# A change to a kernel

A Trainium2 kernel in Tile for eight cores. Each change is traced through the code before it is run; then its result is given, and at the end why.

## The inputs

From the reference program:

~~~python
D_MODEL = 1024
BATCH = 1
SEQ = 256
DEPTH = 2
GRID_W = 64
CTX_LEN = 256
D_FF = 2816
H_RET = 4
RET_DV = D_MODEL // H_RET
RET_DK = RET_DV // 2
RET_CHUNK = 128
H_DIFF = 8
DIFF_DV = D_MODEL // H_DIFF
DIFF_DH = DIFF_DV // 2
Q_BLOCK = 128
ROPE_BASE = 10000.0
RET_DECAY_EXP0 = 5.0
EPS = 1e-6
N_MOD = 9
SPLIT_SIZES = (H_RET * RET_DK, H_RET * RET_DK, H_RET * RET_DV, H_RET * RET_DV,
               H_DIFF * 2 * DIFF_DH, H_DIFF * 2 * DIFF_DH, H_DIFF * DIFF_DV, 2 * D_MODEL)
SPLIT_POINTS = tuple(int(v) for v in np.cumsum(SPLIT_SIZES)[:-1])
IN_WIDTH = int(sum(SPLIT_SIZES))
kernel_name = "hybrid_retention_diffattn_dit_block"
_drawn_inputs = setup_float32
def setup_float32(seed: int = 0) -> dict:
    key = jax.random.key(0)
    ks = jax.random.split(key, 15)
    f32 = jnp.float32
    nrm = lambda k, shape, s: s * jax.random.normal(k, shape, f32)
    decay0 = jnp.log(2.0 ** (RET_DECAY_EXP0 + jnp.arange(H_RET, dtype=f32)) - 1.0)
    return {
        "x": nrm(ks[0], (BATCH, SEQ, D_MODEL), 1.0),
        "c": nrm(ks[1], (BATCH, D_MODEL), 1.0),
        "ctx": nrm(ks[2], (BATCH, CTX_LEN, D_MODEL), 1.0),
        "c_ctx": nrm(ks[3], (D_MODEL,), 1.0),
        "w_ada": nrm(ks[4], (DEPTH, D_MODEL, N_MOD * D_MODEL), D_MODEL ** -0.5),
        "b_ada": nrm(ks[5], (DEPTH, N_MOD * D_MODEL), 0.02),
        "norm_w": 1.0 + nrm(ks[6], (DEPTH, 6, D_MODEL), 0.02),
        "ffn_w_in": nrm(ks[7], (DEPTH, 2, D_MODEL, 2 * D_FF), D_MODEL ** -0.5),
        "ffn_w_out": nrm(ks[8], (DEPTH, 2, D_FF, D_MODEL), D_FF ** -0.5),
        "w_in": nrm(ks[9], (DEPTH, D_MODEL, IN_WIDTH), D_MODEL ** -0.5),
        "w_out": nrm(ks[10], (DEPTH, D_MODEL, D_MODEL), D_MODEL ** -0.5),
        "ret_decay_logit": decay0[None, None, :] + nrm(ks[11], (DEPTH, 2, H_RET), 0.1),
        "ret_gn_w": 1.0 + nrm(ks[12], (DEPTH, H_RET * RET_DV), 0.02),
        "diff_lambda": nrm(ks[13], (DEPTH, 4, DIFF_DH), 0.1),
        "diff_subln_w": 1.0 + nrm(ks[14], (DEPTH, DIFF_DV), 0.02),
    }
def setup_float32(seed=0):
    import zlib
    import numpy as np
    out = dict(_drawn_inputs(seed))
    spreads = {}
    factors = {'ret_gn_w': 5.383, 'diff_lambda': 3.055, 'diff_subln_w': 4.861}
    for name, (base, spread) in spreads.items():
        noise = np.random.default_rng([zlib.crc32(name.encode()), seed]).standard_normal(out[name].shape)
        drawn = base * np.exp(spread * noise) if base else spread * noise
        out[name] = jnp.asarray(drawn.astype(out[name].dtype))
    for name, factor in factors.items():
        out[name] = (out[name] * factor).astype(out[name].dtype)
    return out
def setup_inputs():
    return {k: jnp.asarray(v).astype(jnp.bfloat16) for k, v in setup_float32(0).items()}
~~~

## The kernel

This version passes the check below.

~~~python
import bisect
import contextlib
import math
import numpy as np
import ml_dtypes
import concourse.bass as bass
from concourse import mybir
BF = mybir.dt.bfloat16
F32 = mybir.dt.float32
I32 = mybir.dt.int32
ACT = mybir.ActivationFunctionType
OP = mybir.AluOpType
AX = mybir.AxisListType
G8 = [list(range(8))]
EPS = 1e-6
RC2, RCA, RCB = 0.37551552, -3.3344152, 4.9974213
MAGIC = float(0x5F3759DF)
D = 1024
NCT = 8
T = 256
DFF = 2816
FT = (0, 128, 224)
AX8 = ("core_a", "core_b", "hbm")
def input_shard_spec():
    return {
        "x": (None, AX8, None),
        "ctx": (None, AX8, None),
        "c": (None, AX8),
        "c_ctx": (AX8,),
        "w_ada": (None, AX8, None),
        "ffn_w_out": (None, None, AX8, None),
        "w_out": (None, AX8, None),
    }
NTAB = 1024 + 512
NID = 704
def _pos():
    i = np.arange(128)
    return np.stack([(i // 16) * 32 + t * 16 + i % 16 for t in range(2)])
def _const_table():
    tab = np.zeros((128, NTAB), np.float64)
    p = np.arange(128)
    for t in range(2):
        pos = _pos()[t]
        ang = pos[None, :] * (10000.0 ** (-(p % 64) / 64.0))[:, None]
        rc = (p // 32) % 2
        pos2 = np.where(rc[:, None] == 0, pos[None, :] // 64, pos[None, :] % 64)
        ang2 = pos2 * (10000.0 ** (-(p % 16) / 16.0))[:, None]
        for k, a in enumerate((ang, ang2)):
            tab[:, t * 256 + k * 128:t * 256 + (k + 1) * 128] = np.cos(a)
            tab[:, 512 + t * 256 + k * 128:512 + t * 256 + (k + 1) * 128] = np.sin(a)
        for st in range(2):
            tab[:, 1024 + t * 256 + st * 128:1024 + t * 256 + (st + 1) * 128] = pos[None, :] - _pos()[st][:, None]
    return tab.astype(ml_dtypes.bfloat16)
def _ident_table():
    tab = np.zeros((128, NID), np.float64)
    tab[:, 0:128] = np.eye(128)
    tab[:, 128:256] = 1.0 / D
    tab[:, 512:576] = 1.0
    hi = float(np.float64(EPS).astype(ml_dtypes.bfloat16))
    tab[0, 384:512], tab[1, 384:512] = hi, EPS - hi
    for m in range(128):
        first = (m // 16) % 2 == 0
        tab[m + 16 if first else m - 16, 256 + m] = -1.0 if first else 1.0
        tab[(m + 64) % 128, 576 + m] = -1.0 if m < 64 else 1.0
    return tab.astype(ml_dtypes.bfloat16)
class _Nm:
    def __init__(self, name):
        self.name = name
class _PAP:
    def __init__(self, vt, ap, chain):
        self.vt, self.real, self.chain = vt, ap, chain
        self.tensor = _Nm(vt)
    def _do(self, m, a, k):
        return _PAP(self.vt, getattr(self.real, m)(*a, **k), self.chain + ((m, a, k),))
    def __getitem__(self, idx):
        return self._do("__getitem__", (idx,), {})
    def __getattr__(self, m):
        if m in ("rearrange", "unsqueeze", "broadcast_to", "bitcast"):
            return lambda *a, **k: self._do(m, a, k)
        return getattr(self.real, m)
    def on(self, base):
        for m, a, k in self.chain:
            base = getattr(base, m)(*a, **k)
        return base
class _Eng:
    def __init__(self, rec, real, name):
        self._r, self._e, self._n = rec, real, name
    def __getattr__(self, m):
        f = getattr(self._e, m)
        return lambda *a, **k: self._r.add(self._n, f, m, a, k)
def _is_ap(x):
    return hasattr(x, "tensor") and hasattr(x, "shape")
def _n(x):
    return int(np.prod(list(x.shape)[1:])) if len(x.shape) > 1 else 1
def _psum(x):
    return x.space == bass.MemoryType.PSUM
def _region(a):
    if isinstance(a, _PAP):
        return 0, 128, 1
    ps, pn = a.ap[0]
    ps = max(ps, 1)
    p0, off = divmod(a.offset, ps)
    m = 1
    for st, n in sorted(a.ap[1:]):
        if st == 0 or n == 1:
            continue
        if m == (1 << st) - 1 or (st == 1 and m == 1):
            m = (1 << (st * n)) - 1
        else:
            m = sum(m << (st * i) for i in range(n))
    return p0, p0 + pn, m << off
def _hit(a, b):
    return a[0] < b[1] and b[0] < a[1] and (a[2] & b[2]) != 0
class _Rec:
    LAT = {"PE": 200, "DVE": 150, "ACT": 155, "POOL": 0, "SP": 0, "GP": 200}
    def __init__(self):
        self.ops, self.hist, self.slots, self.first, self.gone = [], {}, {}, {}, set()
        self.prio, self.nvt, self.uses, self.banks = 1, 0, {}, []
    def tile(self, pool, bufs, shape, dt, tag=None, name=None):
        t = pool.tile(shape, dt, tag=tag or name, name=name)
        key = (id(pool), tag or name)
        seq = self.slots.setdefault(key, [])
        nm = t[:].tensor.name
        if len(seq) >= bufs:
            self.first[nm] = seq[-bufs]
        seq.append(nm)
        return t
    def psum(self, shape, dt=F32):
        nm = f"vb{self.nvt}"
        self.nvt += 1
        n = int(np.prod(shape[1:]))
        ap = _PAP(nm, self.banks[0][:], ())
        if dt == BF:
            ap = ap.bitcast(BF)
        ap = ap[0:shape[0], 0:n]
        if len(shape) == 3:
            ap = ap.rearrange("p (a b) -> p a b", a=shape[1])
        self.uses[nm] = 0
        return ap
    def add(self, eng, f, m, args, kw, reads=None, writes=None, dur=None, done=None, dma=0, lead=0):
        if reads is None:
            out = kw.get("out", args[0] if args else None)
            writes = [out] + ([kw["accum_out"]] if kw.get("accum_out") is not None else [])
            rest = list(args[(0 if "out" in kw else 1):]) + [v for k, v in kw.items() if k not in ("out", "accum_out")]
            reads = [a for a in rest if _is_ap(a)]
        if dur is None:
            dur = self.cost(eng, m, writes[0], reads, kw)
        i = len(self.ops)
        deps = set()
        vts = {a.tensor.name for a in list(reads) + list(writes) if isinstance(a, _PAP)}
        for v in vts:
            self.uses[v] += 1
        sp = eng == "SP"
        regs = [(a.tensor.name, _region(a)) for a in reads], [(a.tensor.name, _region(a)) for a in writes]
        for nm, r in regs[0]:
            assert nm not in self.gone, nm
            deps.update(j for j, w, q in self.hist.get(nm, ()) if w and _hit(r, q))
        for nm, r in regs[1]:
            h = self.hist.get(nm)
            if nm in self.first:
                self.gone.add(self.first[nm])
            if nm in self.first:
                deps.update(j for j, _, _ in self.hist.get(self.first[nm], ()))
            deps.update(j for j, _, q in (h or ()) if _hit(r, q) or (eng == "PE" and self.ops[j]["e"] == "PE"))
        for nm, r in regs[0]:
            self.hist.setdefault(nm, []).append((i, False, r))
        for nm, r in regs[1]:
            self.hist.setdefault(nm, []).append((i, True, r))
        self.ops.append(dict(vts=vts, pr=(self.prio, i), e=eng, f=f, m=m, a=args, k=kw, d=dur, done=done if done is not None else dur, deps=deps, dma=dma, lead=lead,
                             n=max(1, _n(kw["rhs"]) if "rhs" in kw else int(reads[0].shape[0]) if eng == "PE" else 1),
                             rows=int(reads[0].shape[0]) if eng == "PE" else 0,
                             w=writes[0].tensor.name))
        return i
    @staticmethod
    def cost(eng, m, out, reads, kw):
        n = _n(out)
        if eng == "PE":
            n = _n(kw["rhs"]) if "rhs" in kw else int(reads[0].shape[0])
            return max(n, 32) / 1.95
        n = max([n] + [_n(r) for r in reads])
        if eng == "ACT":
            return 51 + n / 1.2 + (0 if _psum(reads[0]) else 43) + (186 if kw.get("accum_out") is not None else 0)
        if eng == "DVE":
            sb = not any(_psum(r) for r in reads if _n(r) > 1) and not _psum(out)
            two = sb and all(mybir.dt.size(r.dtype) == 2 for r in reads + [out] if _n(r) > 1)
            if m in ("tensor_mul", "tensor_add", "tensor_sub", "tensor_tensor"):
                n = n / 2 if two else n
            elif m in ("tensor_scalar", "tensor_copy"):
                n = n / 4 if two else (n / 2 if sb else n)
            elif m == "reciprocal":
                n = 8 * n
            return 69 + n / 0.96
        return 300
    def emit(self, tc):
        ops = self.ops
        n = len(ops)
        succ = [[] for _ in range(n)]
        for i, o in enumerate(ops):
            for j in o["deps"]:
                succ[j].append(i)
        left = [len(o["deps"]) for o in ops]
        fin = [0.0] * n
        base = [300.0] * n
        free = dict.fromkeys(self.LAT, 300.0)
        dma = 0.0
        TICK, OFF, ENTRY = 8192 / 2.4, 8500.0, 3060
        cols = {}
        def clock(t):
            k = int((t + OFF) // TICK)
            if cols.get(k - 1, 0) < ENTRY:
                return 1.2
            return 2.4 if cols.get(k - 2, 0) < ENTRY else 1.95
        where, uses, last = {}, dict(self.uses), {}
        pset = {int(v[2:]) for o in ops if o["pr"][0] > 0 for v in o["vts"]}
        pend = sorted(pset)
        avail = {b: 0.0 for b in range(len(self.banks))}
        sp_next = [i for i, o in enumerate(ops) if o["e"] == "SP"]
        spp = 0
        ready = {i for i in range(n) if left[i] == 0}
        order = []
        while ready:
            m, cand = 1e18, []
            for i in ready:
                o = ops[i]
                if o["e"] == "SP" and i != sp_next[spp]:
                    continue
                est = max(free[o["e"]], base[i])
                new = [v for v in o["vts"] if v not in where]
                if new:
                    if o["pr"][0] > 0:
                        v = int(new[0][2:])
                        if len(avail) <= 1 + min(3, bisect.bisect_left(pend, v)):
                            continue
                    elif not avail:
                        continue
                    est = max(est, min(avail.values()))
                if "paced" in o:
                    est = max(est, dma - o["lead"] - 300)
                m = min(m, est)
                cand.append((est, i))
            est, i = min((c for c in cand if c[0] <= m + 30), key=lambda c: ops[c[1]]["pr"])
            o = ops[i]
            e = o["e"]
            for v in o["vts"]:
                if v not in where:
                    where[v] = min(avail, key=lambda q: avail[q])
                    del avail[where[v]]
                    if int(v[2:]) in pset:
                        pend.remove(int(v[2:]))
            if e == "PE":
                o["d"] = o["done"] = max(o["n"] / clock(est) + 2, 16 if clock(est) > 2 else 27)
                k = int((est + OFF) // TICK)
                cols[k] = cols.get(k, 0) + o["n"] * o["rows"] / 128
            if o["dma"]:
                st = max(est + o["lead"], dma + (750 if o.get("comm") == "rs" else 0))
                dma = st + o["dma"]
                fin[i] = max(est + o["done"], dma + (900 if e == "SP" else 250))
            else:
                fin[i] = est + o["done"]
            free[e] = est + o["d"]
            for v in o["vts"]:
                uses[v] -= 1
                last[v] = max(last.get(v, 0), fin[i] + self.LAT[e])
                if uses[v] == 0:
                    avail[where[v]] = last[v]
            if e == "SP":
                spp += 1
            o["t"] = est
            order.append(i)
            ready.discard(i)
            for j in succ[i]:
                p = ops[j]
                same = p["e"] == e
                lat = 0 if same and e in ("PE", "POOL", "SP") and not o["dma"] else self.LAT[e]
                base[j] = max(base[j], fin[i] + lat)
                left[j] -= 1
                if left[j] == 0:
                    ready.add(j)
        assert len(order) == n
        order.sort(key=lambda i: ops[i]["t"])
        done = sorted((fin[i], i) for i in order if ops[i]["e"] in ("PE", "DVE", "ACT"))
        for i in order:
            if "paced" in ops[i]:
                k = bisect.bisect_left(done, (ops[i]["t"], 0)) - 1
                if k >= 0 and done[k][0] > ops[i]["t"] - 2500:
                    ops[i]["gate"] = done[k][1]
        where_at = {i: k for k, i in enumerate(order)}
        groups = []
        for i in order:
            if "comm" in ops[i]:
                free_by = [j for j in ops[i]["deps"] if ops[j]["w"] != ops[i]["src"].tensor.name]
                if (ops[i]["comm"] == "ag" and groups and len(groups[-1]) < 3
                        and all(where_at[j] < where_at[groups[-1][0]] for j in free_by)):
                    groups[-1].append(i)
                else:
                    groups.append([i])
        head = {g[0]: (n, g) for n, g in enumerate(groups)}
        stack, cc, slot = contextlib.ExitStack(), None, {}
        def sub(x):
            return x.on(self.banks[where[x.vt]][:]) if isinstance(x, _PAP) else x
        for i in order:
            o = ops[i]
            if "comm" not in o:
                o["ins"] = o["f"](*[sub(x) for x in o["a"]], **{k: sub(v) for k, v in o["k"].items()})
                continue
            if i in head:
                stack.close()
                gn, g = head[i]
                cc = stack.enter_context(tc.collective(
                    replica_groups=G8, sems=len(g), stream=f"g{gn % 4}", shared_outs=[ops[j]["dst"] for j in g],
                    shared_ins=[ops[j]["src"] for j in g if ops[j]["comm"] == "rs"]))
                slot = dict(zip(g, cc.sems))
            rs = o["comm"] == "rs"
            kw = dict(reduce=o["pat"], op=OP.add) if rs else dict(repeat=o["pat"])
            inc = cc.remote_dma_broadcast_einops(o["dst"], o["src"], remote_sem=slot[i], **kw)
            cc.wait_inc(slot[i], inc, acquire=[o["dst"]], acquire_for_writing=[o["src"]] if rs else [])
        stack.close()
        return max(fin)
def kernel(tc, ins, outs):
    nc = tc.nc
    R = _Rec()
    V, S, PE = _Eng(R, nc.vector, "DVE"), _Eng(R, nc.scalar, "ACT"), _Eng(R, nc.tensor, "PE")
    GP = _Eng(R, nc.gpsimd, "POOL")
    with contextlib.ExitStack() as es:
        BUFS = {"wp": 1, "cp": 1, "ap": 2, "qp": 1, "mp": 1, "sp": 1}
        pools = {n: es.enter_context(tc.tile_pool(name=n, bufs=b)) for n, b in BUFS.items()}
        pp = es.enter_context(tc.tile_pool(name="ps", bufs=1, space=bass.MemoryType.PSUM))
        R.banks = [pp.tile([128, 512], F32, name=f"bank{i}") for i in range(8)]
        class _Pool:
            def __init__(self, n):
                self.n = n
            def tile(self, shape, dt, tag=None, name=None):
                return R.tile(pools[self.n], BUFS[self.n], shape, dt, tag=tag, name=name)
        wp, cp, ap, qp, mp, sp = (_Pool(n) for n in ("wp", "cp", "ap", "qp", "mp", "sp"))
        psum = R.psum
        def nbytes(x):
            return int(np.prod(list(x.shape))) * mybir.dt.size(x.dtype)
        idd = nc.inline_tensor(_ident_table(), name="identtab")
        tabd = nc.inline_tensor(_const_table(), name="consttab")
        idt = cp.tile([128, NID], BF, name="idt")
        tab = cp.tile([128, NTAB], BF, name="tab")
        xin = cp.tile([32, 2, D], BF, name="xin")
        cin = cp.tile([128, 2], BF, name="cin")
        adaA = wp.tile([128, 2048], BF, name="adaA")
        rows = cp.tile([96, 3, 128], BF, name="rows")
        def early(q, out, in_):
            R.add("SP", lambda: q.dma_start(out=out, in_=in_), "dma", (), {}, reads=[], writes=[out],
                  dur=200, done=1900, dma=max(100, nbytes(out) / 330), lead=1000)
        A, Q = nc.scalar, nc.sync
        early(Q, cin[:, 0:1], ins["c"].rearrange("o k -> k o"))
        early(A, cin[:, 1:2], ins["c_ctx"][:].unsqueeze(1))
        early(Q, adaA[:, 0:1024], ins["w_ada"][0][:, 0:1024])
        early(A, adaA[:, 1024:2048], ins["w_ada"][0][:, 1024:2048])
        early(Q, xin[:, 1, :], ins["ctx"][0])
        early(Q, idt[:], idd[:, :])
        early(Q, xin[:, 0, :], ins["x"][0])
        early(Q, rows[:, 0, :], ins["norm_w"].rearrange("l n (c p) -> (l n c) p", p=128))
        early(Q, rows[0:72, 1:3, :], ins["b_ada"].rearrange("l (j p) -> j l p", p=128))
        pid = nc.sync.partition_id()
        ident, onesd, rotm, rotr = idt[:, 0:128], idt[:, 128:256], idt[:, 256:384], idt[:, 576:704]
        epsr, one2 = idt[0:2, 384:512], idt[0:2, 512:544]
        adas, wins, wouts, mixw, mixo = {}, {}, {}, {}, {}
        def load(out, in_, eff=1.0):
            def emit():
                i = nc.sync.dma_start(out=out, in_=in_)
                g = R.ops[k].get("gate")
                if g is not None:
                    tc.add_manual_dep(i.ins, R.ops[g]["ins"].ins.name,
                                      mybir.DependencyInfo(mybir.DependencyClass.Sync, mybir.DependencyReason.DATA),
                                      reason="pace")
                return i
            k = R.add("SP", emit, "dma", (), {}, reads=[], writes=[out], dur=450, done=2100,
                      dma=max(100, eff * nbytes(out) / 330), lead=1030)
            R.ops[k]["paced"] = True
        def load_ada(l):
            t = wp.tile([128, 9216], BF, tag="ada", name=f"ada{l}")
            lo = 2048 if l == 0 else 0
            n = (9216 - lo) // 1024
            for i in range(n):
                a = lo + i * 1024
                load(t[:, a:a + 1024], ins["w_ada"][l][:, a:a + 1024])
            adas[l] = t
        def load_ffn_in(l, i):
            t = wp.tile([128, 8, 704], BF, tag=f"fi{(2 * l + i) % 3}", name=f"fi{l}{i}")
            src = ins["ffn_w_in"][l, i].rearrange("(k p) c -> p k c", p=128)
            for k in range(0, 8, 4):
                for h in range(2):
                    load(t[:, k:k + 4, h * 352:(h + 1) * 352],
                         src[:, k:k + 4, bass.ds(pid * 352 + h * DFF, 352)])
            wins[l, i] = t
        def load_ffn_out(l, i):
            t = wp.tile([128, 3, D], BF, tag=f"fo{(2 * l + i) % 3}", name=f"fo{l}{i}")
            src = ins["ffn_w_out"][l, i]
            load(t[:, 0:2, :], src[0:256, :].rearrange("(k p) c -> p k c", p=128))
            load(t[32:128, 2, :], src[256:352, :])
            V.memset(t[0:32, 2, :], 0.0)
            wouts[l, i] = t
        hd = pid // 2
        odd = pid % 2
        def load_mix(l):
            t = wp.tile([128, 8, 1280], BF, tag="mw", name=f"mw{l}")
            src = ins["w_in"][l].rearrange("(k p) c -> p k c", p=128)
            offs = [hd * 128, hd * 128 + 512, pid * 128 + 3072, pid * 128 + 4096,
                    pid * 128 + 1024, None, pid * 128 + 5120, pid * 128 + 2048,
                    pid * 128 + 6144, pid * 128 + 7168]
            offs[5] = hd * 256 + (1 - odd) * 128 + 1024
            for j in [0, 1, 2, 3, 4, 5, 6, 7, 8, 9]:
                for k in (0, 4):
                    load(t[:, k:k + 4, j * 128:(j + 1) * 128], src[:, k:k + 4, bass.ds(offs[j], 128)], 2.0)
            mixw[l] = t
            o = wp.tile([128, D], BF, name=f"mo{l}")
            load(o[:], ins["w_out"][l])
            mixo[l] = o
        load_ffn_in(0, 0)
        load_ffn_out(0, 0)
        load_ada(0)
        dl = cp.tile([128, 2, 2], BF, name="dl")
        lamv = cp.tile([128, 2, 4, 64], BF, name="lamv")
        wg = cp.tile([128, 2, 2, 128], BF, name="wg")
        for l in range(2):
            load(dl[:, l, :], ins["ret_decay_logit"][l][:, bass.ds(hd, 1)]
                 .rearrange("a b -> b a").partition_broadcast(128))
            load(lamv[:, l, :, :], ins["diff_lambda"][l].unsqueeze(0).partition_broadcast(128))
            load(wg[:, l, 0, :], ins["ret_gn_w"][l:l + 1, bass.ds(pid * 128, 128)].partition_broadcast(128))
            load(wg[:, l, 1, :], ins["diff_subln_w"][l:l + 1, :].partition_broadcast(128))
        load(tab[:], tabd[:, :])
        load_mix(0)
        load_ffn_in(0, 1)
        load_ffn_out(0, 1)
        cos4 = tab[:, 0:512].rearrange("p (t k q) -> p t k q", t=2, k=2)
        sin4 = tab[:, 512:1024].rearrange("p (t k q) -> p t k q", t=2, k=2)
        def tr(in_, pp, ff):
            t = psum([ff, pp], BF)
            PE.transpose(t[:], in_, ident[0:pp, 0:pp])
            return t
        th0 = cp.tile([128, 2], F32, name="th0")
        S.activation(th0[:], cin[:], ACT.Tanh, scale=0.5)
        sc = cp.tile([128, 2], F32, name="sc")
        V.scalar_tensor_tensor(sc[:], th0[:], 1.0, cin[:], op0=OP.add, op1=OP.mult)
        scb = cp.tile([128, 2], BF, name="scb")
        V.tensor_scalar(scb[:], sc[:], 0.5, None, op0=OP.mult)
        nwT = cp.tile([128, 2, 6, 8], F32, name="nwT")
        pt = tr(rows[0:96, 0, :], 96, 128)
        V.tensor_copy(nwT[:].rearrange("p l n c -> p (l n c)"), pt[:])
        baT = cp.tile([128, 2, 72], F32, name="baT")
        for l in range(2):
            pt = tr(rows[0:72, 1 + l, :], 72, 128)
            V.tensor_copy(baT[:, l, :], pt[:])
        mod = {}
        for l in range(2):
            mod[l] = cp.tile([128, 72, 2], F32, name=f"mod{l}")
        def ada(l, lo, hi, wt):
            n = hi - lo
            ps = psum([128, n, 2])
            for j in range(n):
                PE.matmul(ps[:, j, :], lhsT=wt[:, (lo + j) * 128:(lo + j + 1) * 128], rhs=scb[:],
                          start=True, stop=True)
            part = qp.tile([128, n, 2], F32, tag="adp", name="adp")
            S.copy(part[:], ps[:])
            allp = qp.tile([128, 8, n, 2], F32, tag="adall", name="adall")
            gather(allp[:], part[:], "R p j s -> S p R j s")
            V.tensor_reduce(mod[l][:, lo:hi, :], allp[:].rearrange("p r j s -> p j s r"), axis=AX.X, op=OP.add)
            V.tensor_tensor(mod[l][:, lo:hi, :], mod[l][:, lo:hi, :],
                            baT[:, l, lo:hi].unsqueeze(2).broadcast_to([128, n, 2]), op=OP.add)
        def comm(kind, dst, src, pat, **model):
            k = R.add("POOL", None, kind, (), {}, reads=[src], writes=[dst], **model)
            R.ops[k].update(comm=kind, dst=dst, src=src, pat=pat)
        def gather(dst, src, pat):
            comm("ag", dst, src, pat, dur=100, done=1370 + nbytes(dst) / 360, lead=400, dma=max(300, nbytes(dst) / 360))
        def scatter(dst, src):
            comm("rs", dst, src, "R p S f -> S p f", dur=800, done=1390 + nbytes(src) / 180, lead=1170, dma=nbytes(src) / 180)
        coef = {}
        BC = [128, 8, 16]
        def coef_ab(l, b, streams=(1, 0)):
            tmp = sp.tile([128, 8, 2], F32, tag="ctmp", name="ctmp")
            m = mod[l]
            V.scalar_tensor_tensor(tmp[:], m[:, (3 * b + 1) * 8:(3 * b + 2) * 8, :], 1.0,
                                   nwT[:, l, 2 * b, :].unsqueeze(2).broadcast_to([128, 8, 2]), op0=OP.add, op1=OP.mult)
            for s in streams:
                A = ap.tile(BC, BF, tag=f"coA{s}", name="co")
                S.mul(A[:], tmp[:, :, s].unsqueeze(2).broadcast_to(BC), RC2)
                B = ap.tile(BC, BF, tag=f"coB{s}", name="co")
                S.copy(B[:], m[:, 24 * b:24 * b + 8, s].unsqueeze(2).broadcast_to(BC))
                coef["A", l, b, s], coef["B", l, b, s] = A, B
        def coef_g(l, b, streams=(1, 0)):
            tmp = sp.tile([128, 8, 2], F32, tag="ctmp", name="ctmp")
            V.scalar_tensor_tensor(tmp[:], mod[l][:, (3 * b + 2) * 8:(3 * b + 3) * 8, :], (RC2 if b == 1 else 0.5 * RC2),
                                   nwT[:, l, 2 * b + 1, :].unsqueeze(2).broadcast_to([128, 8, 2]),
                                   op0=OP.mult, op1=OP.mult)
            for s in streams:
                Gt = ap.tile(BC, BF, tag=f"coG{s}", name="co")
                S.copy(Gt[:], tmp[:, :, s].unsqueeze(2).broadcast_to(BC))
                coef["G", l, b, s] = Gt
        xres = {}
        def load_res(s):
            pt = psum([128, 8, 32], BF)
            for c in range(8):
                PE.transpose(pt[:, c, :], xin[:, s, c * 128:(c + 1) * 128], ident[0:32, 0:32])
            for t in range(2):
                xt = cp.tile(BC, F32, name=f"xr{s}{t}")
                V.tensor_copy(xt[:], pt[:, :, t * 16:(t + 1) * 16])
                xres[s, t] = xt
        def rsq(v, n, tag, dt):
            y0 = sp.tile([128, n], F32, tag=f"ny{tag}", name="ny")
            V.tensor_scalar(y0[:].bitcast(I32), v.bitcast(I32), -0.5, MAGIC, op0=OP.mult, op1=OP.add)
            a = sp.tile([128, n], F32, tag=f"na{tag}", name="na")
            V.tensor_mul(a[:], y0[:], y0[:])
            w = sp.tile([128, n], F32, tag=f"nw{tag}", name="nw")
            V.tensor_mul(w[:], a[:], v)
            p = sp.tile([128, n], F32, tag=f"np{tag}", name="np")
            V.scalar_tensor_tensor(p[:], w[:], RCA, w[:], op0=OP.add, op1=OP.mult)
            r = sp.tile([128, n], dt, tag=f"nr{tag}", name="nr")
            V.scalar_tensor_tensor(r[:], p[:], RCB, y0[:], op0=OP.add, op1=OP.mult)
            return r
        def rstd_of(src, h):
            sq = sp.tile(BC, BF, tag=f"sq{h}", name="sq")
            S.activation(sq[:], src, ACT.Square)
            v = psum([128, 16])
            for c in range(8):
                PE.matmul(v[:], lhsT=onesd, rhs=sq[:, c, :], start=(c == 0), stop=False)
            PE.matmul(v[:], lhsT=epsr, rhs=one2[:, 0:16], start=False, stop=True)
            return rsq(v[:], 16, h, BF)[:].unsqueeze(1).broadcast_to(BC)
        def post(l, b, h, y):
            z = sp.tile(BC, BF, tag=f"z{h}", name="z")
            V.tensor_mul(z[:], y, coef["G", l, b, h[0]][:])
            r = rstd_of(y, h)
            u = sp.tile(BC, BF, tag=f"u{h}", name="u")
            V.tensor_mul(u[:], z[:], r)
            xt = xres[h]
            V.tensor_add(xt[:], xt[:], u[:])
        def pre(l, b, h):
            xt = xres[h]
            r = rstd_of(xt[:], h)
            xa = sp.tile(BC, BF, tag=f"xa{h}", name="xa")
            V.tensor_mul(xa[:], xt[:], coef["A", l, b, h[0]][:])
            h1 = sp.tile(BC, BF, tag=f"h1{h}", name="h1")
            V.tensor_mul(h1[:], xa[:], r)
            hh = sp.tile(BC, BF, tag=f"h{h}", name="h")
            V.tensor_add(hh[:], h1[:], coef["B", l, b, h[0]][:])
            hT = qp.tile([128, 8, 8, 16], BF, tag=f"hT{h}", name="hT")
            gather(hT[:], hh[:], "R p c t -> S p R c t")
            return hT
        def out_proj(h, nk, wt, rhs, scale):
            src = qp.tile([128, 8, 8, 16], BF, tag=f"src{h}", name="src")
            for cc in range(2):
                ps = psum([128, 4, 128])
                for c2 in range(4):
                    for i in range(nk):
                        PE.matmul(ps[:, c2, :], lhsT=wt(i, cc * 4 + c2), rhs=rhs(i), start=(i == 0), stop=(i == nk - 1))
                S.mul(src[:, :, cc * 4:cc * 4 + 4, :].rearrange("p r c t -> p c r t"),
                      ps[:].rearrange("p c (r t) -> p c r t", t=16), scale)
            y = ap.tile(BC, BF, tag=f"y{h}", name="y")
            scatter(y[:].rearrange("p c t -> p (c t)"), src[:].rearrange("p r c t -> p r (c t)"))
            return y[:]
        def ffn(l, i, h, hT):
            w, wo = wins[l, i], wouts[l, i]
            hid = sp.tile([128, 3, 128], BF, tag=f"hid{h}", name="hid")
            ps = [psum([128, 3, 128]), psum([128, 3, 128])]
            for half in range(2):
                for j, f0 in enumerate(FT):
                    for k in range(8):
                        PE.matmul(ps[half][:, j, :], lhsT=w[:, k, half * 352 + f0:half * 352 + f0 + 128],
                                  rhs=hT[:, :, k, :], start=(k == 0), stop=(k == 7))
            th = sp.tile([128, 3, 128], BF, tag=f"th{h[0]}", name="th")
            S.activation(th[:], ps[0][:], ACT.Tanh, scale=0.5)
            u = sp.tile([128, 3, 128], BF, tag=f"hu{h[0]}", name="hu")
            V.scalar_tensor_tensor(u[:], th[:], 1.0, ps[0][:], op0=OP.add, op1=OP.mult)
            V.tensor_mul(hid[:], u[:], ps[1][:])
            return out_proj(h, 3, lambda i2, c: wo[:, i2, c * 128:(c + 1) * 128], lambda i2: hid[:, i2, :], 0.5)
        P_, kv, hCs, Us, Ps = {}, {}, {}, {}, {}
        def proj(l, h, hT, full):
            s, t = h
            w = mixw[l]
            hC = qp.tile([128, 8, 128], BF, tag=f"hC{h}", name="hC")
            V.tensor_copy(hC[:].rearrange("p c (r t) -> p c r t", t=16), hT[:].rearrange("p r c t -> p c r t"))
            hCs[h] = hC
            if t == 0:
                kv[s] = (qp.tile([128, 4, 2, 128], BF, tag=f"qk{s}", name="qk"),
                         qp.tile([128, 2, 384], BF, tag=f"v{s}", name="vt"))
            qk, vt = kv[s]
            kinds = (0, 1, 2, 3) if full else (1, 3)
            ps = psum([128, len(kinds), 128])
            for n, c in enumerate(kinds):
                for k in range(8):
                    PE.matmul(ps[:, n, :], lhsT=w[:, k, c * 128:(c + 1) * 128], rhs=hC[:, k, :],
                              start=(k == 0), stop=(k == 7))
            if s == 0:
                raw = mp.tile([128, 4, 128], BF, tag="raw", name="raw")
                S.copy(raw[:], ps[:])
                pr = psum([128, 4, 128])
                PE.matmul(pr[:, 0:2, :], lhsT=rotr, rhs=raw[:, 0:2, :], start=True, stop=True)
                PE.matmul(pr[:, 2:4, :], lhsT=rotm, rhs=raw[:, 2:4, :], start=True, stop=True)
                t1 = mp.tile([128, 4, 128], BF, tag="t1", name="t1")
                t2 = mp.tile([128, 4, 128], BF, tag="t2", name="t2")
                B4 = [128, 2, 2, 128]
                def v4(x):
                    return x.rearrange("p (a b) q -> p a b q", a=2)
                V.tensor_mul(v4(t1[:]), v4(raw[:]), cos4[:, t].unsqueeze(2).broadcast_to(B4))
                V.tensor_mul(v4(t2[:]), v4(pr[:]), sin4[:, t].unsqueeze(2).broadcast_to(B4))
                V.tensor_add(qk[:, :, t, :], t1[:], t2[:])
            elif full:
                S.copy(qk[:, :, t, :], ps[:])
            else:
                S.copy(qk[:, 1::2, t, :], ps[:])
            pv = psum([128, 384])
            for k in range(8):
                PE.matmul(pv[:], lhsT=hC[:, k, :], rhs=w[:, k, 512:896], start=(k == 0), stop=(k == 7))
            S.copy(vt[:, t, :], pv[:])
        def gates(l, h):
            w, hC = mixw[l], hCs[h]
            pg = psum([128, 384])
            for k in range(8):
                PE.matmul(pg[:], lhsT=hC[:, k, :], rhs=w[:, k, 896:1280], start=(k == 0), stop=(k == 7))
            U = mp.tile([128, 2, 128], BF, tag=f"U{h}", name="U")
            th = mp.tile([128, 384], BF, tag=f"gth{h}", name="gth")
            S.activation(th[:], pg[:], ACT.Tanh, scale=0.5)
            u1 = mp.tile([128, 128], BF, tag=f"gu{h}", name="gu")
            V.scalar_tensor_tensor(u1[:], th[:, 0:128], 1.0, pg[:, 0:128], op0=OP.add, op1=OP.mult)
            u2 = mp.tile([128, 128], BF, tag=f"gu2{h}", name="gu2")
            V.scalar_tensor_tensor(u2[:], th[:, 128:256], 1.0, u1[:], op0=OP.add, op1=OP.mult)
            V.tensor_mul(U[:, 0, :], u2[:], P_["wgs"][:, l, 0, :])
            V.scalar_tensor_tensor(U[:, 1, :], th[:, 256:384], 1.0, P_["wgs"][:, l, 1, :], op0=OP.add, op1=OP.mult)
            Us[h] = U
        def scores(l, h):
            s, t = h
            src = [1, 0] if s == 0 else [1]
            ns = len(src)
            qk = kv[s][0]
            Z = sp.tile([128, 2], F32, tag=f"Z{h}", name="Z")
            Ps[h] = [Z]
            for c in range(2):
                ps = psum([128, ns * 256])
                for g, q in enumerate(src):
                    PE.matmul(ps[:, g * 256:(g + 1) * 256], lhsT=qk[64 * c:64 * c + 64, 2, t, :],
                              rhs=kv[q][0][64 * c:64 * c + 64, 3, :, :], start=True, stop=True)
                nm = sp.tile([128, 1], F32, tag=f"nm{h}{c}", name="nm")
                V.reduce_max(nm[:], ps[:], axis=AX.X, negate=True)
                p = qp.tile([128, ns * 256], BF, tag=f"P{h}{c}", name="P")
                S.activation(p[:], ps[:], ACT.Exp, bias=nm[:], accum_out=Z[:, c:c + 1])
                Ps[h].append(p)
        def attn(l, h):
            s, t = h
            src = [1, 0] if s == 0 else [1]
            ns = len(src)
            qk = kv[s][0]
            ps = psum([128, 2 * ns, 128])
            for g, q in enumerate(src):
                for st in range(2):
                    PE.matmul(ps[:, 2 * g + st, :], lhsT=kv[q][0][:, 1, st, :], rhs=qk[:, 0, t, :], start=True, stop=True)
            ST = qp.tile([128, 2 * ns, 128], BF, tag=f"ST{h}", name="ST")
            M = P_["M"][l]
            V.tensor_mul(ST[:], ps[:], M[:, t, 4 - 2 * ns:4, :] if s == 1 else M[:, t])
            py = psum([128, 256])
            for st in range(2 * ns):
                PE.matmul(py[:], lhsT=ST[:, st, :], rhs=kv[src[st // 2]][1][:, st % 2, 0:256],
                          start=(st == 0), stop=(st == 2 * ns - 1))
            mv = sp.tile([128, 3], F32, tag=f"mv{h}", name="mv")
            ysb = mp.tile([128, 128], F32, tag=f"ysb{h}", name="ysb")
            bs = sp.tile([128, 6], F32, tag=f"bs{h}", name="bs")
            V.bn_stats(bs[:], py[:])
            V.bn_aggr(mv[:, 0:2], bs[:])
            S.copy(ysb[:], py[:, 0:128])
            Z, P = Ps[h][0], Ps[h][1:]
            rz = sp.tile([128, 2], F32, tag=f"rz{h}", name="rz")
            V.reciprocal(rz[:], Z[:])
            V.tensor_mul(rz[:, 1:2], rz[:, 1:2], P_["nlam"][:, l:l + 1])
            Dg = mp.tile([128, 2, 128], BF, tag=f"Dg{h}", name="Dg")
            for c in range(2):
                V.tensor_scalar(Dg[:, c, :], ident, rz[:, c:c + 1], None, op0=OP.mult)
            pa = psum([128, 2 * ns, 128])
            for st in range(2 * ns):
                for c in range(2):
                    PE.matmul(pa[:, st, :], lhsT=P[c][:, st * 128:(st + 1) * 128], rhs=Dg[:, c, :],
                              start=(c == 0), stop=(c == 1))
            at = mp.tile([128, 2 * ns, 128], BF, tag=f"at{h}", name="at")
            S.copy(at[:], pa[:])
            po = psum([128, 128])
            for st in range(2 * ns):
                PE.matmul(po[:], lhsT=at[:, st, :], rhs=kv[src[st // 2]][1][:, st % 2, 256:384],
                          start=(st == 0), stop=(st == 2 * ns - 1))
            junk = mp.tile([128, 128], BF, tag=f"junk{h}", name="junk")
            S.activation(junk[:], po[:], ACT.Square, scale=128.0 ** -0.5, accum_out=mv[:, 2:3])
            ms = sp.tile([128, 2], F32, tag=f"ms{h}", name="ms")
            V.tensor_scalar(ms[:], mv[:, 1:3], EPS, None, op0=OP.add)
            rn = rsq(ms[:], 2, f"m{h}", F32)
            U = Us[h]
            yn = mp.tile([128, 128], BF, tag=f"yn{h}", name="yn")
            V.tensor_scalar(yn[:], ysb[:], mv[:, 0:1], rn[:, 0:1], op0=OP.subtract, op1=OP.mult)
            yu = mp.tile([128, 128], BF, tag=f"yu{h}", name="yu")
            V.tensor_mul(yu[:], yn[:], U[:, 0, :])
            m2 = mp.tile([128, 128], BF, tag=f"m2{h}", name="m2")
            V.scalar_tensor_tensor(m2[:], po[:], rn[:, 1:2], U[:, 1, :], op0=OP.mult, op1=OP.mult)
            m3 = mp.tile([128, 128], BF, tag=f"m3{h}", name="m3")
            V.tensor_add(m3[:], m2[:], yu[:])
            pT = psum([128, 128], BF)
            PE.transpose(pT[:], m3[:], ident)
            mT = qp.tile([128, 128], BF, tag=f"mT{h}", name="mT")
            V.tensor_copy(mT[:], pT[:])
            wo = mixo[l]
            return out_proj(h, 1, lambda i2, c: wo[:, c * 128:(c + 1) * 128], lambda i2: mT[:], 1.0)
        def setup_decay():
            dlf = cp.tile([128, 4], F32, name="dlf")
            V.tensor_copy(dlf[:], dl[:].rearrange("p l d -> p (l d)"))
            dab = cp.tile([128, 4], F32, name="dab")
            V.tensor_scalar(dab[:], dlf[:], -1.0, None, op0=OP.mult)
            V.tensor_tensor(dab[:], dab[:], dlf[:], op=OP.max)
            S.activation(dab[:], dab[:], ACT.Exp, scale=-1.0)
            S.activation(dab[:], dab[:], ACT.Ln, bias=1.0)
            lg = cp.tile([128, 4], F32, name="lg")
            V.tensor_scalar(lg[:], dlf[:], 0.0, None, op0=OP.min)
            V.tensor_sub(lg[:], lg[:], dab[:])
            P_["lg"] = lg
        def setup_mix():
            lg = P_["lg"]
            lprod = cp.tile([128, 2, 2, 64], F32, name="lprod")
            V.tensor_tensor(lprod[:], lamv[:, :, 0::2, :], lamv[:, :, 1::2, :], op=OP.mult)
            lsum = cp.tile([128, 4], F32, name="lsum")
            V.tensor_reduce(lsum[:], lprod[:].rearrange("p l a d -> p (l a) d"), axis=AX.X, op=OP.add)
            S.activation(lsum[:], lsum[:], ACT.Exp)
            nlam = cp.tile([128, 2], F32, name="nlam")
            lsv = lsum[:].rearrange("p (l a) -> p l a", a=2)
            V.tensor_sub(nlam[:], lsv[:, :, 1], lsv[:, :, 0])
            lam_init = [0.8 - 0.6 * math.exp(-0.3 * l) for l in range(2)]
            for l in range(2):
                V.tensor_scalar(nlam[:, l:l + 1], nlam[:, l:l + 1], -lam_init[l], None, op0=OP.add)
            wgs = cp.tile([128, 2, 2, 128], BF, name="wgs")
            for l in range(2):
                V.tensor_scalar(wgs[:, l, 0, :], wg[:, l, 0, :], 0.25 * RC2, None, op0=OP.mult)
                V.tensor_scalar(wgs[:, l, 1, :], wg[:, l, 1, :], 0.5 * (1.0 - lam_init[l]) * RC2, None, op0=OP.mult)
            dist = tab[:, 1024:1536].rearrange("p (t a) -> p t a", t=2)
            lnk = cp.tile([128, 1], F32, name="lnk")
            V.memset(lnk[:], -0.5 * math.log(128.0))
            M = {l: cp.tile([128, 2, 4, 128], BF, name=f"M{l}") for l in range(2)}
            for i, (o, sgn, off, cmp) in enumerate(((2, 1.0, 0.0, OP.is_ge), (2, -1.0, 0.0, OP.is_le),
                                                    (0, 1.0, 256.0, None), (0, -1.0, 256.0, None))):
                dd = qp.tile([128, 2, 256], F32, tag=f"src{(1, i % 2)}", name="dd")
                V.tensor_scalar(dd[:], dist, sgn, off, op0=OP.mult, op1=OP.max if cmp else OP.add)
                if cmp:
                    mk = mp.tile([128, 2, 256], BF, tag="raw", name="mk")
                    V.tensor_scalar(mk[:], dist, 0.0, None, op0=cmp)
                for l in range(2):
                    dst = M[l][:, :, o:o + 2, :].rearrange("p t a q -> p t (a q)")
                    e = dst if i % 2 == 0 else mp.tile([128, 2, 256], BF, tag="t1", name="e")[:]
                    S.activation(e, dd[:], ACT.Exp, scale=lg[:, 2 * l + i % 2:2 * l + i % 2 + 1], bias=lnk[:])
                    if cmp:
                        V.tensor_mul(e, e, mk[:])
                    if i % 2:
                        V.tensor_add(dst, dst, e)
            P_.update(nlam=nlam, wgs=wgs, M=M)
        def scale_dq(l):
            wq = mixw[l][:, :, 256:384]
            V.tensor_scalar(wq, wq, 0.125, None, op0=OP.mult)
        def at(p, f):
            def g(*a, **k):
                old, R.prio = R.prio, p
                r = f(*a, **k)
                R.prio = old
                return r
            return g
        post, pre = at(0, post), at(0, pre)
        coef_ab, coef_g, setup_mix, setup_decay = (at(2, f) for f in (coef_ab, coef_g, setup_mix, setup_decay))
        scale_dq = at(2, scale_dq)
        at(-1, ada)(0, 0, 16, adaA)
        load_res(1)
        load_res(0)
        at(-1, coef_ab)(0, 0)
        C, X = [(1, 0), (1, 1)], [(0, 0), (0, 1)]
        hs, ys = {}, {}
        for h in C + X:
            hs[h] = pre(0, 0, h)
        setup_decay()
        for l in range(2):
            last = l == 1
            for n, h in enumerate(C + X):
                ys[h] = ffn(l, 0, h, hs[h])
                if l == 0 and n == 0:
                    ada(0, 16, 72, adas[0])
                    coef_g(0, 0)
                    coef_ab(0, 1)
            if l == 0:
                load_ada(1)
                load_ffn_in(1, 0)
                load_ffn_out(1, 0)
            for h in C:
                post(l, 0, h, ys[h])
                hs[h] = pre(l, 1, h)
            if l == 0:
                setup_mix()
            scale_dq(l)
            for h in X:
                post(l, 0, h, ys[h])
                hs[h] = pre(l, 1, h)
            for h in C:
                proj(l, h, hs[h], not last)
            if not last:
                for h in C:
                    scores(l, h)
                for h in C:
                    gates(l, h)
                for h in C:
                    ys[h] = attn(l, h)
            for h in X:
                proj(l, h, hs[h], True)
            for h in X:
                scores(l, h)
            for h in X:
                gates(l, h)
            for h in X:
                ys[h] = attn(l, h)
            if l == 0:
                load_mix(1)
                load_ffn_in(1, 1)
                load_ffn_out(1, 1)
                coef_g(0, 1)
                coef_ab(0, 2)
                ada(1, 0, 72, adas[1])
                coef_g(0, 2)
            else:
                coef_g(1, 1, (0,))
                coef_ab(1, 2, (0,))
                coef_g(1, 2, (0,))
            act = X if last else C + X
            for h in act:
                post(l, 1, h, ys[h])
                hs[h] = pre(l, 2, h)
            for h in act:
                ys[h] = ffn(l, 1, h, hs[h])
            if l == 0:
                coef_ab(1, 0)
                coef_g(1, 0)
                coef_ab(1, 1)
            for h in act:
                post(l, 2, h, ys[h])
                if not last:
                    hs[h] = pre(l + 1, 0, h)
        R.prio = 0
        fins = []
        for t in range(2):
            xb = cp.tile(BC, BF, name=f"xb{t}")
            V.tensor_copy(xb[:], xres[0, t][:])
            pt = psum([16, 8, 128], BF)
            for c in range(8):
                PE.transpose(pt[:, c, :], xb[:, c, :], ident)
            xo = qp.tile([16, D], BF, tag=f"src{(0, t)}", name="xo")
            S.copy(xo[:, 0:512], pt[:, 0:4, :].rearrange("t c f -> t (c f)"))
            V.tensor_copy(xo[:, 512:1024], pt[:, 4:8, :].rearrange("t c f -> t (c f)"))
            fin = wp.tile([16, 8, D], BF, tag=("ada", "mw")[t], name=f"fin{t}")
            gather(fin[:], xo[:], "R p f -> S p R f")
            fins.append(fin)
        with tc.manual_schedule():
            est = R.emit(tc)
        print("model", est)
        ov = outs[0][0].rearrange("(r t p) f -> t p r f", t=2, p=16)
        nc.sync.dma_start(out=ov[0], in_=fins[0][:])
        nc.scalar.dma_start(out=ov[1], in_=fins[1][:])
~~~

## The check

Each version is built for the chip and then run in the instruction-level simulator with its race detector on. The run must end, and the outputs must be finite and agree with the reference within bounds. A version can fail by a data race, a semaphore race, a deadlock, NaN or inf, wrong values, a read of memory that it has not written, or a refusal by the build. The simulator fills memory that was never written with NaN and refuses most reads of bytes that still belong to an earlier tile. Tile gives a tile its slot at its first write; tiles of one tag take their slots in the order in which the code first writes them, while other ready work may be reordered; a deadlock over slots is found when the kernel is built.

## Change 1, to the kernel above

~~~diff
--- before.py
+++ after.py
@@ -179,7 +179,7 @@
             return max(n, 32) / 1.95
         n = max([n] + [_n(r) for r in reads])
         if eng == "ACT":
-            return 51 + n / 1.2 + (0 if _psum(reads[0]) else 43) + (186 if kw.get("accum_out") is not None else 0)
+            return (2600 if ACT.Ln in kw.values() else 0) + 51 + n / 1.2 + (0 if _psum(reads[0]) else 43) + (186 if kw.get("accum_out") is not None else 0)
         if eng == "DVE":
             sb = not any(_psum(r) for r in reads if _n(r) > 1) and not _psum(out)
             two = sb and all(mybir.dt.size(r.dtype) == 2 for r in reads + [out] if _n(r) > 1)
@@ -204,6 +204,7 @@
         free = dict.fromkeys(self.LAT, 300.0)
         dma = 0.0
         TICK, OFF, ENTRY = 8192 / 2.4, 8500.0, 3060
+        WARM, warm = 3400, []
         cols = {}
         def clock(t):
             k = int((t + OFF) // TICK)
@@ -248,6 +249,17 @@
                     if int(v[2:]) in pset:
                         pend.remove(int(v[2:]))
             if e == "PE":
+                if free[e] > 5000 and est - free[e] > 400 and any(avail[q] <= free[e] for q in avail):
+                    wb = min(avail, key=lambda q: avail[q])
+                    t = free[e] + 5
+                    while t + 256 / clock(t) + 60 < est:
+                        k = int((t + OFF) // TICK)
+                        if cols.get(k, 0) < WARM:
+                            warm.append((t, wb))
+                            cols[k] = cols.get(k, 0) + 256
+                            t += 256 / clock(t) + 3
+                        else:
+                            t = (k + 1) * TICK - OFF + 1
                 o["d"] = o["done"] = max(o["n"] / clock(est) + 2, 16 if clock(est) > 2 else 27)
                 k = int((est + OFF) // TICK)
                 cols[k] = cols.get(k, 0) + o["n"] * o["rows"] / 128
@@ -284,6 +296,7 @@
                 k = bisect.bisect_left(done, (ops[i]["t"], 0)) - 1
                 if k >= 0 and done[k][0] > ops[i]["t"] - 2500:
                     ops[i]["gate"] = done[k][1]
+        order.sort(key=lambda i: (ops[i]["t"], i))
         where_at = {i: k for k, i in enumerate(order)}
         groups = []
         for i in order:
@@ -295,10 +308,14 @@
                 else:
                     groups.append([i])
         head = {g[0]: (n, g) for n, g in enumerate(groups)}
+        emit_seq = sorted([(ops[i]["t"], 0, i) for i in order] + [(t, 1, b) for t, b in warm])
         stack, cc, slot = contextlib.ExitStack(), None, {}
         def sub(x):
             return x.on(self.banks[where[x.vt]][:]) if isinstance(x, _PAP) else x
-        for i in order:
+        for _, kind, i in emit_seq:
+            if kind:
+                self.fill(self.banks[i])
+                continue
             o = ops[i]
             if "comm" not in o:
                 o["ins"] = o["f"](*[sub(x) for x in o["a"]], **{k: sub(v) for k, v in o["k"].items()})
@@ -705,7 +722,7 @@
             V.tensor_scalar(dab[:], dlf[:], -1.0, None, op0=OP.mult)
             V.tensor_tensor(dab[:], dab[:], dlf[:], op=OP.max)
             S.activation(dab[:], dab[:], ACT.Exp, scale=-1.0)
-            S.activation(dab[:], dab[:], ACT.Ln, bias=1.0)
+            S.activation(dab[:], dab[:], func=ACT.Ln, bias=1.0)
             lg = cp.tile([128, 4], F32, name="lg")
             V.tensor_scalar(lg[:], dlf[:], 0.0, None, op0=OP.min)
             V.tensor_sub(lg[:], lg[:], dab[:])
@@ -834,6 +851,7 @@
                 if not last:
                     hs[h] = pre(l + 1, 0, h)
         R.prio = 0
+        R.fill = lambda b: nc.tensor.matmul(b[:, 0:256], lhsT=ident, rhs=idt[:, 0:256], start=True, stop=True)
         fins = []
         for t in range(2):
             xb = cp.tile(BC, BF, name=f"xb{t}")
~~~

### Trace

1. The hunks, in order.
 - `cost`: adds 2600 to an ACT op if `ACT.Ln in kw.values()`. Model time only.
 - `WARM, warm = 3400, []`: constants and a list.
 - In the PE branch: for an idle gap, picks a bank `wb` from `avail`, appends `(t, wb)` pairs and updates `cols`.
 - `order.sort(key=lambda i: (ops[i]["t"], i))`: breaks ties by index.
 - `emit_seq` merges ops and fills by time; the loop calls `self.fill(self.banks[i])`.
 - `func=ACT.Ln` becomes a keyword.
 - `R.fill`: a matmul of `ident` with `idt[:, 0:256]` into `b[:, 0:256]`.

2. Cost hunk. Does the keyword form disturb `add`? The call has args `(dab, dab)` and kw `func`, `bias=1.0`. `out` is args[0]; `rest` is args[1:] plus `ACT.Ln` and 1.0. `_is_ap` keeps only things with `tensor` and `shape`, so `reads` is `[dab]` as before. `emit` calls `f(*a, func=ACT.Ln, bias=1.0)`. The printed code never showed this parameter's name; the Trainium skill writes the instruction as `func(scale * in + bias)`, which fits but does not prove the keyword. The membership test compares an enum with floats and APs; no ACT call passes a `_PAP` by keyword. How a real AP compares lies outside the printed lines. The effect is that the one Ln op takes about 2.6 us longer in the model, the order of one table switch.

3. Does the new cost alter correctness? The schedule shifts, but every op is placed only when `left[j] == 0`, after all its `deps`. Tag reuse is carried by `self.first` through deps on every accessor of the displaced tile. Neither depends on durations.

4. Gap branch: which bank is `wb`? Just before it, any new virtual tile of op `o` runs `del avail[where[v]]`, so the bank of `o` has left `avail`. A bank is in `avail` either from the start (0.0) or after `uses[v] == 0`, with `avail[where[v]] = last[v]`, the last access's finish plus LAT. The test `any(avail[q] <= free[e] ...)` implies that the minimum also satisfies it, and an empty `avail` gives False, so `min` is never called on nothing.

5. Can a live tile occupy `wb` at a fill's time? Old tile: all its uses are already scheduled and each has `t < fin <= last[v] <= free[e]`, while the first fill has `t = free[e] + 5`. So in `emit_seq` every old access comes before the fill. New tile: every `psum(...)` result in the code is first touched by `PE.matmul` or `PE.transpose`: `tr`, `ada`, `load_res`, `rstd_of`, `out_proj`, `ffn`, `proj`, `gates`, `scores`, `attn` and the final transpose. A later claimant of `wb` is therefore a PE op with `est >= free["PE"]`, which is the current `est + d`, while fills stop at `t + 256/clock(t) + 60 < est`. So fills never fall inside a bank's tenancy.

6. Could an op on another engine, handled later in the loop but with a smaller `t`, touch `wb`? It would have to use a virtual tile placed in `wb`; such a tile has uses left, and then its bank would not be in `avail`. The question closes on `if uses[v] == 0`.

7. Loop by hand. Take free 6000, est 7000, clock 1.2 and low `cols`. t=6005: 6005+213+60 < 7000, append, t becomes about 6221. Next 6437, then 6654: 6654+273 = 6927 < 7000, append, t = 6870; 7143 is not below 7000, stop. Four fills; the last ends at about 6867. With `cols[k] >= 3400` the else arm sets `t = (k + 1) * TICK - OFF + 1`, whose tick is k+1, so t strictly grows and the loop ends. 2.4 and 1.95 also end it.

8. Accumulation. A fill has `start=True`, which on the Trainium skill's PSUM page clears written bits over the whole 2 KiB bank in the quadrants written. Does that break an open group? Step 5 shows that no tile is live in `wb`, so no group is open there. The next tenant's groups start themselves: `start=True`, `start=(k == 0)`, `start=(c == 0)`, `start=(i == 0)`, `start=(st == 0)`, or a transpose. So stale sums of the fill are overwritten in every column a group writes. Readers read only the columns the tenant wrote, as their shapes match.

9. Fill on real timing. The model's times are guesses; actual readers of `wb` may finish late. The fill is issued through `nc.tensor.matmul` on the tile `bank{i}`, and is traced after the readers; Tile records the write-after-read on that tile and emits the wait. The next tenant's matmul follows on the same PE queue; the TensorE page says that matmuls start and complete in program order. Can a bank collision arise? DVE or ACT reads of the new tenant wait on that tenant's matmuls, which finish after the fill. A K=64 score matmul starting at partition 64 could follow a fill into the same bank; the fill uses all four row groups, so the two cannot run side by side in distinct row tiles of one tiling mode.

10. Operands of the fill. `ident` is [128,128] bf16, `idt[:, 0:256]` is [128,256] bf16, and the output [128,256] fp32 is 1024 bytes, half a bank. `idt` is written by one `early` DMA, sixth on SP, each with d=200, so its `t` is about 1300. Fills need `free[e] > 5000`, so the load is traced first and the read waits for it. Nothing writes `idt` again. Values there are 0, 1 and 1/1024, all finite.

11. Names. `R.fill` is an instance attribute set before `R.emit(tc)`, so `self.fill(b)` passes just the bank. In `for _, kind, i`, kind 1 carries a bank number and `continue` skips `ops[i]`. Tuples hold only numbers, so the sort cannot fail.

12. Tie order. deps always satisfy j < i, so index order at equal `t` is a topological order. PE ops are at least 16 apart, SP at least 200, POOL at least 100, so no queue order changes. Bank hand-over carries LAT of 150 or more, so a reused bank has no tie.

13. Gates and collectives. `gate` uses an op with fin below the load's `t`, hence traced earlier, so `ops[g]["ins"]` exists. Fills sit inside an open `tc.collective` just as ordinary ops do. Group membership is recomputed from the new `order`; an "ag" joins only if its freeing ops precede the group's head, `where_at[j] < where_at[groups[-1][0]]`, and a fill touches no `dst` or `src`. All eight cores run the same deterministic schedule, so collectives stay in one order. Does a fill add a wait cycle? It waits only for earlier-traced readers and `idt`, so no.

14. Weighing. The riskiest new access is the fill's write to `wb`; `any(avail[q] <= free[e] for q in avail)` together with the stop before `est` closes it. What remains is the `func` keyword, an AP comparison, and a changed schedule meeting the collective machinery; no printed line turns any of these into a fault. The forecast is that the version passes.

Verdict before the run: it passes the check (chance of passing: 84 in 100).

### Result

The version passed the check.

## Why change 1 passed

A near version read memory that it had not written, or went out of bounds:

~~~text
concourse.bass_interp.WorkerFailure: Worker process crashed during simulation: 1 (exit code 1), 2 (exit code 1), 4 (exit code 1), 5 (exit code 1), 6 (exit code 1), 7 (exit code 1), 8 (exit code 1)
Worker 1 raised RuntimeError: Attempt to read data for sbuf tensor idt_123 (id: 6) accessed memory that's uninitialized
(The other workers' errors are in this exception's `raised`, and on stderr.)
~~~

From that version to this one:

~~~diff
--- before.py
+++ after.py
@@ -250,5 +250,5 @@
                         pend.remove(int(v[2:]))
             if e == "PE":
-                if order and est - free[e] > 400 and any(avail[q] <= free[e] for q in avail):
+                if free[e] > 5000 and est - free[e] > 400 and any(avail[q] <= free[e] for q in avail):
                     wb = min(avail, key=lambda q: avail[q])
                     t = free[e] + 5
~~~

The risky spot is the fill's read of `idt` in `nc.tensor.matmul(b[:, 0:256], lhsT=ident, rhs=idt[:, 0:256], start=True, stop=True)`. This matmul never passes through `add`, so `deps` does not place it after the load. Only its time in `emit_seq` does.

The `idt` load is the sixth `early` DMA, and with `dur=200` from 300 its `t` is 1300. This version asks `free[e] > 5000`, so no fill has a time below 5005. The load is emitted first, and Tile, which tracks read-after-write, makes the fill wait for it.

The near version asked only `order and est - free[e] > 400`. At the first PE op `free["PE"]` is still 300, and the first DMAs already make `order` non-empty. The earliest input, `cin`, finishes at 2200 or later, so the gap exceeds 400. Every bank still in `avail` stands at 0.0. The first fill therefore gets time 305, ahead of the load at 1300, and reads `idt` before any write. The message names exactly that: `idt_123`, "uninitialized".

The rule is from the code and the message: an op outside the dependency record needs its producer emitted earlier. The fill's PSUM write is kept clear of live tiles by `any(avail[q] <= free[e] for q in avail)` and the stop before `est`.

The trace in hindsight. Step 10 decided it: the load's `t` of about 1300 against `free[e] > 5000`. The last step ranked the bank write as riskiest; the near run shows the `idt` read was an equally exposed access, already closed in step 10. 

Recounted: `idt` is sixth on SP, 300 + 5 × 200 = 1300; step 7's four fills start at about 6005, 6221, 6438 and 6654.

Step 2 left the `func` keyword and the enum-against-AP comparison to unprinted code; the pass settles both for the build and simulator. Step 14's doubt about the changed schedule meeting the collective machinery is settled there too. A run on the chip: not run.

To carry over. When filler instructions are inserted by modelled time outside the scheduler's dependency record, check that their earliest time lies after the emission of the load of every operand, not only that their output bank is free.
